# A change to a kernel

A Trainium2 kernel in Tile. Each change is traced through the code before it is run; then its result is given, and at the end why.

## The inputs

From the reference program:

~~~python
D_MODEL = 1024
BATCH = 1
SEQ = 1024
DEPTH = 2
N_MIXERS = 2
HEAD_DIM_A = 64
DIL_GROUPS = ((128, 1), (512, 4), (2048, 16))
HEADS_PER_GROUP_A = 6
N_HEADS_A = HEADS_PER_GROUP_A * len(DIL_GROUPS)
WIDTH_A = N_HEADS_A * HEAD_DIM_A
N_BUCKETS = 32
T5_MAX_DISTANCE = 1024
N_HEADS_B = 16
QK_NOPE_DIM = 64
QK_ROPE_DIM = 32
V_HEAD_DIM = 64
Q_LORA_RANK = 256
KV_LORA_RANK = 128
WIDTH_B = N_HEADS_B * V_HEAD_DIM
IN_B = Q_LORA_RANK + KV_LORA_RANK + QK_ROPE_DIM + WIDTH_B
ROPE_THETA = 10000.0
Q_BLOCK = 128
DEPTH_A = (DEPTH + N_MIXERS - 1) // N_MIXERS
DEPTH_B = DEPTH // N_MIXERS
DEEPNORM_ALPHA = (2.0 * DEPTH) ** 0.25
DEEPNORM_BETA = (8.0 * DEPTH) ** -0.25
LN_EPS = 1e-5
RMS_EPS = 1e-6
NEG_INF = -1e30
DA_HEADS = 4
DA_QK_DIM = 64
DA_V_DIM = 2 * DA_QK_DIM
DA_ROT_DIM = DA_QK_DIM // 4
ROPE_THETA_2 = 500000.0
RET_HEADS = 4
RET_QK_DIM = 32
RET_V_DIM = 2 * RET_QK_DIM
RET_THETA = 10000.0
RET_CHUNK = 128
POOL_GROUPS = 4
POOL_DIM = 64
IN_WIDTH = 2560
D_FF = 2816
def setup_inputs(seed=0):
    out = dict(first_inputs(seed))
    for name, value in second_inputs(seed + 1).items():
        if name != "x":
            out[name + "_2"] = value
    return out
def setup_inputs(seed=0):
    import zlib
    import numpy as np
    out = dict(_drawn_inputs(seed))
    spreads = {}
    factors = {'rel_bias': 8.0, 'ada_b': 8.0, 'b_q_norm': 8.0, 'b_w_uq': 7.866, 'b_kv_norm': 8.0}
    for name, (base, spread) in spreads.items():
        noise = np.random.default_rng([zlib.crc32(name.encode()), seed]).standard_normal(out[name].shape)
        drawn = base * np.exp(spread * noise) if base else spread * noise
        out[name] = __import__('jax').numpy.asarray(drawn.astype(out[name].dtype))
    for name, factor in factors.items():
        out[name] = (out[name] * factor).astype(out[name].dtype)
    return out
~~~

## The kernel

This version passes the check below. Parts that the changes do not touch are left out, as marked.

~~~python
import itertools
import math
from contextlib import ExitStack, contextmanager
import numpy as np
import concourse.bass as bass
import concourse.bacc as bacc
import concourse.tile as tile
from concourse import bass_utils, mybir
from concourse.masks import make_identity
F32 = mybir.dt.float32
F32R = mybir.dt.float32r
I32 = mybir.dt.int32
AF = mybir.ActivationFunctionType
OP = mybir.AluOpType
# ... lines 15 to 17 left out
P = 128
S = 1024
D = 1024
NT = 8
KT = 8
NEG = -1e30
WA = 1152
DILS = (1, 4, 16)
ALPHA = 4.0 ** 0.25
HB = 16
IN_B = 1440
DFF = 2816
NCT = DFF // P
def host_constants():
# ... lines 32 to 34 left out
    for g, dil in enumerate(DILS):
        for i in range(512):
            off = i - 255
            if abs(off) > 64:
                oh[32, g, i] = 1.0
                continue
# ... lines 41 to 86 left out
class UT:
    def __init__(self, k, name):
        self.hi = [k.ut.tile([P, 4, KT, P], F32R, tag=f"uh{h}", name=f"uh{h}_{name}") for h in range(2)]
        self.lo = [k.ut.tile([P, 4, KT, P], F32R, tag=f"ul{h}", name=f"ul{h}_{name}") for h in range(2)]
    def rhs(self, part, half, kt):
        return (self.hi if part == 0 else self.lo)[half][:, :, kt, :]
    def lhs(self, part, t, kt):
        return (self.hi if part == 0 else self.lo)[t // 4][:, t % 4, kt, :]
class Pools:
    def __init__(self, rest, tags):
        self.rest, self.tags = rest, tags
    def tile(self, shape, dtype, **kw):
        return self.tags.get(kw.get("tag"), self.rest).tile(shape, dtype, **kw)
class TagPool:
    def __init__(self, k, ctx, name, bufs, side):
        self.k, self.ctx, self.name, self.bufs, self.side, self.pools = k, ctx, name, bufs, side, {}
    def reserve(self, *tags):
        for t in tags:
            self.pools[t] = self.k.pool(self.ctx, f"{self.name}_{t}", bufs=self.bufs, side=self.side)
    def tile(self, shape, dtype, **kw):
        t = kw.get("tag") or kw["name"]
        if t.startswith("dconst"):
            return self.pools["dconst"].tile(shape, dtype, **kw)
        if t not in self.pools:
            self.reserve(t)
        return self.pools[t].tile(shape, dtype, **kw)
PASSES = ((1, 0), (0, 0), (0, 1))
class Kern:
    def __init__(self, nc, tc, ins, out):
# ... lines 116 to 118 left out
        self.pin = False
        self.ps = Pools(None, {})
    def mm(self, *args, **kw):
        ins = self.nc.tensor.matmul(*args, **kw)
        if self.pin:
            self.tc.keep_in_program_order(ins)
    def tr(self, *args):
        ins = self.nc.tensor.transpose(*args)
        if self.pin:
            self.tc.keep_in_program_order(ins)
    def nm(self, s):
        self.n += 1
        return f"{s}_{self.n}"
    def pool(self, ctx, name, bufs=1, space=None, side="left"):
        kw = {} if space is None else {"space": space}
# ... lines 134 to 136 left out
    def tags(self, ctx, name, bufs=1, side="left"):
# ... lines 138 to 142 left out
    def pp(self, tag, bufs, shape=None):
        return self.ps.tile(shape or [P, 512], F32, tag=tag, bufs=bufs, name=self.nm(tag))
    def raw(self, shape=None):
        return self.wr.tile(shape or [P, 1024], F32, tag="wr", bufs=5, name=self.nm("wr"))
    def split(self, hi, lo, src, scale=None):
        nc = self.nc
        if scale is None:
# ... lines 150 to 154 left out
    def wsplit(self, hi, lo, raw, eng=None, cut=1):
        self.nc.vector.tensor_copy(hi, raw)
        n = hi.shape[-1] // cut
        for c in range(cut):
            cs = slice(c * n, (c + 1) * n)
            (eng or self.nc.gpsimd).tensor_tensor(lo[..., cs], raw[..., cs], hi[..., cs].bitcast(F32), OP.subtract)
    def bcast_load(self, dst, row):
        self.nc.sync.dma_start(dst, row.partition_broadcast(P))
    def load_w(self, pool, w, c0, n, kts=KT, tag="w", bufs=None, dve=0, cut=1):
        nc = self.nc
        step = min(kts, max(1, 1024 // n))
        res = []
        kw = {} if bufs is None else {"bufs": bufs}
        for k0 in range(0, kts, step):
            m = min(step, kts - k0)
            r = self.raw([P, step, n])
            nc.sync.dma_start(r[:, :m], w[k0 * P:(k0 + m) * P, c0:c0 + n].rearrange("(k p) n -> p k n", p=P))
            hi = pool.tile([P, step, n], F32R, tag=tag + "h", name=self.nm(tag + "h"), **kw)
            lo = pool.tile([P, step, n], F32R, tag=tag + "l", name=self.nm(tag + "l"), **kw)
            eng = nc.vector if dve and (k0 // step) % dve == 0 else nc.gpsimd
            self.wsplit(hi[:, :m], lo[:, :m], r[:, :m], eng, cut)
            res += [(hi[:, j], lo[:, j]) for j in range(m)]
        return res
    def gemm_T(self, w, ut, out, cols=slice(0, P)):
# ... lines 179 to 190 stand in the diff
        for kt in range(kts):
            for a, b in PASSES:
                self.mm(ps, lhs(b, kt), w[kt][a][:, cols], start=(m == 0), stop=(m == 3 * kts - 1))
                m += 1
    def transposes(self, dst, src, n):
        for k in range(n):
            self.tr(dst[:, k], src[:, k * P:(k + 1) * P], self.ident)
    def to_T(self, src, ut, t):
        for h in range(2):
            ps = self.pp("t", 2, [P, 4, P])
            self.transposes(ps, src[:, h * 512:(h + 1) * 512], 4)
            ks = slice(h * 4, h * 4 + 4)
            self.split(ut.hi[t // 4][:, t % 4, ks], ut.lo[t // 4][:, t % 4, ks], ps)
    def rsqrt(self, y, v, pool, src=None, mul=1.0, eps=0.0):
        nc = self.nc
        t = pool.tile(list(v.shape), F32, tag="rs", bufs=4, name=self.nm("rs"))
        yi = y.bitcast(I32)
        if src is not None:
            nc.vector.tensor_scalar(v, src, mul, eps, OP.mult, OP.add)
        nc.vector.tensor_scalar(yi, v.bitcast(I32), 1, None, OP.arith_shift_right)
        if v.shape[-1] == 1 and len(v.shape) == 2:
            m = pool.tile(list(v.shape), F32, tag="rs2", bufs=4, name=self.nm("rs"))
            nc.vector.tensor_scalar(m, v, -0.5, None, OP.mult)
            nc.vector.tensor_scalar(yi, yi, -1, 0x5F3759DF, OP.mult, OP.add)
            for _ in range(3):
                nc.vector.scalar_tensor_tensor(t, y, y, m, OP.mult, OP.mult)
                nc.vector.scalar_tensor_tensor(y, t, 1.5, y, OP.add, OP.mult)
            return
        nc.vector.tensor_scalar(yi, yi, -1, 0x5F3759DF, OP.mult, OP.add)
        for _ in range(3):
            nc.vector.tensor_tensor(t, y, y, OP.mult)
            nc.vector.scalar_tensor_tensor(t, t, -0.5, v, OP.mult, OP.mult)
            nc.vector.scalar_tensor_tensor(y, t, 1.5, y, OP.add, OP.mult)
    def silu2(self, out, src, tmp):
        self.nc.scalar.activation(tmp, src, AF.Tanh, scale=0.5)
        self.nc.vector.scalar_tensor_tensor(out, tmp, 1.0, src, OP.add, OP.mult)
# ... lines 227 to 234 left out
    def setup(self, ctx):
# ... lines 236 to 238 left out
        self.ut = self.pool(ctx, "ut")
        self.dr = self.pool(ctx, "dram", space=DRAM)
        self.ident = self.cp.tile([P, P], F32, name="ident")
        make_identity(nc, self.ident)
        self.xs = [self.dr.tile([S, D], F32, name=f"xs{j}") for j in range(2)]
        self.modd = self.dr.tile([4, 1024], F32, name="modd")
    def transposed_columns(self, dst, rows_ap, nrow, pool):
        nc = self.nc
        t = pool.tile([nrow, P], F32, tag="tc", bufs=2, name=self.nm("tc"))
        nc.sync.dma_start(t, rows_ap)
        ps = self.pp("t", 2)
        self.tr(ps[:, :nrow], t, self.ident[:nrow, :nrow])
        nc.vector.tensor_copy(dst, ps[:, :nrow])
    def phase_A(self, x_in):
        nc, i = self.nc, self.i
        with ExitStack() as ctx:
            self.wp = self.tags(ctx, "wp", bufs=3)
            ut = UT(self, "a")
            cs = self.cp.tile([P, KT], F32, name="cs")
            tvd = self.dr.tile([18, 512], F32, name="tvd")
            tbd = self.dr.tile([18, P, 512], F32, name="tbd")
            with ExitStack() as c0:
                tp = self.tags(c0, "a0", side="right")
                self.psum(c0, "txm")
                c8 = tp.tile([P, KT], F32, name="c8")
                self.transposed_columns(c8, i["c"].rearrange("o (k p) -> (o k) p", p=P), KT, tp)
                self.silu2(cs, c8, cs)
                nc.vector.tensor_scalar(cs, cs, 0.5, None, OP.mult)
                xT = tp.tile([P, KT, S], F32, name="xT")
# ... lines 268 to 278 left out
                self.ones = self.cp.tile([P, 1], F32, name="ones")
                nc.vector.memset(self.ones, 1.0)
                mc = tp.tile([P, 16], F32, name="mc")
                self.transposed_columns(mc, i["ada_b"][0, 0:2048].rearrange("(k p) -> k p", p=P), 16, tp)
                nc.vector.tensor_scalar(mc[:, 8:], mc[:, 8:], 1.0, None, OP.add)
                cz = tp.tile([P, KT + 1, 256], F32, name="cz")
                nc.gpsimd.memset(cz, 0.0)
                for kt in range(KT + 1):
                    nc.gpsimd.tensor_copy(cz[:, kt, ::17], (cs[:, kt:kt + 1] if kt < KT else self.ones).to_broadcast([P, 16]))
                acc = tp.tile([P, 2, 1024], F32, name="acc")
                mp = self.pp("m", 1, [16, P])
                self.ready[0] = self.load_w(self.wp, i["a_w_in"][0], 0, P)
                def add_rows(j, kt, src, start=False, stop=False):
                    for q in range(8):
                        c = j * 8 + q
                        self.mm(mp, cz[:, kt, c * 16:c * 16 + 16], src[:, q * P:(q + 1) * P],
                                         start=start and c == 0, stop=stop and c == 15)
                KD = 6
                for kt in range(KT):
                    for j in range(2):
                        r = self.raw()
                        nc.sync.dma_start(r, i["ada_w"][0, kt * P:(kt + 1) * P, j * 1024:(j + 1) * 1024])
                        if kt >= KD:
                            add_rows(j, kt, r, kt == KD)
                        elif kt == 0:
                            nc.vector.tensor_scalar(acc[:, j], r, cs[:, 0:1], None, OP.mult)
                        else:
                            nc.vector.scalar_tensor_tensor(acc[:, j], r, cs[:, kt:kt + 1], acc[:, j], OP.mult, OP.add)
                for j in range(2):
                    add_rows(j, KT, acc[:, j], stop=True)
                row = tp.tile([16, P], F32, name="row")
                nc.vector.tensor_copy(row, mp)
                mt = self.pp("t", 2)
                self.tr(mt[:, :16], row, self.ident[:16, :16])
                nc.vector.tensor_tensor(mc, mc, mt[:, :16], OP.add)
                for kt in range(KT):
                    xm = tp.tile([P, S], F32, tag="xt", bufs=4, name=self.nm("xm"))
                    nc.vector.tensor_scalar(xm, xT[:, kt], mc[:, 8 + kt:9 + kt], mc[:, kt:kt + 1], OP.mult, OP.add)
                    for h in range(2):
                        hs = slice(h * 512, (h + 1) * 512)
# ... lines 319 to 328 left out
                tvs = []
                for g in range(3):
                    ps = self.pp("x", 4)
                    self.mm(ps[:6, :], rb[:, g * 6:(g + 1) * 6], oh[:, g, :], start=True, stop=True)
                    tvs.append(tp.tile([6, 512], F32, tag="tv", bufs=3, name=self.nm("tv")))
                    nc.vector.tensor_copy(tvs[g], ps[:6, :])
                for g in range(3):
                    nc.sync.dma_start(tvd[g * 6:(g + 1) * 6, :], tvs[g])
                    nc.sync.dma_start(tbd[g * 6:(g + 1) * 6],
                                      tvd[g * 6:(g + 1) * 6, None, :].to_broadcast([6, P, 512]))
            self.psum(ctx, "tg")
            c1 = ExitStack()
            self.psum(c1, "", "so")
            ag = self.tags(ctx, "ag")
            lp = Pools(self.tags(c1, "al", side="right"), {t: ag for t in ("sg", "wb", "xs", "o")})
            yT = self.dr.tile([WA, S], F32, name="yTa")
            std = self.dr.tile([3, S, 12], F32, name="std")
            wtd = self.dr.tile([3, 3, 2, S], F32, name="wtd")
            parts = [([3 * g + hp for g in range(3)], yT.rearrange("(g h p) n -> h g p n", g=3, p=P)[hp])
# ... lines 348 to 405 stand in the diff
        nc = self.nc
        c0 = g * 384 + hp * P
        w = self.load_w(self.wp, w_in, 3 * WA + c0, P)
# ... lines 409 to 459 stand in the diff
        c0 = g * 384 + hp * P
        def perm(ap):
            return ap.rearrange("p (i d) -> p d i", d=dil)
        def flat(ap):
            return ap.rearrange("p (d i) -> p d i", d=dil)
        hl = S // dil // 2
        halves = [slice(0, hl), slice(hl, 2 * hl)]
        out = res[hp * 3 + g] = []
        def project(wc, evac):
# ... lines 469 to 477 stand in the diff
                out.append((t, None))
                copy = nc.scalar.copy if nme == "q" else nc.vector.tensor_copy
                yield from project(wc, lambda h, ps: copy(flat(t)[:, :, halves[h]], ps))
            else:
                hi = lp.tile([P, S], F32R, tag=nme + "h", bufs=2, name=self.nm(nme + "h"))
                lo = lp.tile([P, S], F32R, tag=nme + "l", bufs=2, name=self.nm(nme + "l"))
                out.append((hi, lo))
                yield from project(wc, lambda h, ps: self.split(flat(hi)[:, :, halves[h]], flat(lo)[:, :, halves[h]], ps))
        vt = lp.tile([P, S], F32, tag="vt", bufs=1, name=self.nm("vt"))
        yield from project(2 * WA, lambda h, ps: nc.scalar.copy(flat(vt)[:, :, halves[h]], ps))
        vh = lp.tile([P, NT, P], F32R, tag="vh", bufs=2, name=self.nm("vh"))
        vl = lp.tile([P, NT, P], F32R, tag="vl", bufs=2, name=self.nm("vl"))
        out.append((vh, vl))
        for h in range(2):
            tp = self.pp("t", 2, [P, 4, P])
            self.transposes(tp, vt[:, h * 512:(h + 1) * 512], 4)
            self.split(vh[:, h * 4:h * 4 + 4], vl[:, h * 4:h * 4 + 4], tp)
        yield
    def dil_batches(self, lp, hp, g, tbd, std, qkv, os):
# ... lines 497 to 499 left out
        def perm(ap):
            return ap.rearrange("p (i d) -> p d i", d=dil)
        def flat(ap):
            return ap.rearrange("p (d i) -> p d i", d=dil)
        o = os[hp, g] = lp.tile([P, S], F32, tag="o", bufs=3, name=self.nm("o"))
        class Head:
            def __init__(self, a):
                self.a, self.r0 = a, a * 64
                T = lp.tile([P, 384], F32, tag="T", bufs=2, name=kern.nm("T"))
                src = tbd[g * 6 + hp * 2 + a]
# ... lines 510 to 514 left out
                if g == 0:
                    bat.append((64, 128, [(0, 0, 64), (960, 896, 0)], [T[0:64, 128:256], T[0:64, 64:192]]))
                    for j0 in (1, 3, 5, 7):
                        js = [j for j in (j0, j0 + 1) if j < 8]
                        bat.append((128, 256, [(128 * j - 64, 128 * j - 128, 128 * j) for j in js], [T[:, 64:320]]))
                elif g == 1:
                    for qt in range(2):
                        bs = T[:, 128:384] if qt == 0 else T[:, 0:256]
                        for ph in (0, 2):
                            bat.append((128, 256, [(p * 256 + qt * P, p * 256, p * 256 + qt * P)
                                                   for p in (ph, ph + 1)], [bs]))
                else:
                    for j0 in (0, 4):
                        bat.append((128, 128, [(j * P, j * P, j * P) for j in range(j0, j0 + 4)], [T[:, 128:256]]))
# ... lines 529 to 532 left out
                self.jobs = []
                for n, b in enumerate(bat):
                    self.jobs.append(Job(self, col, n == len(bat) - 1, *b))
                    col += len(b[2])
            def finish(self):
# ... lines 538 to 542 left out
                else:
                    nc.scalar.mul(perm(orow), flat(ops[:64, :]), 0.5)
                for sidx, tl_ in ((0, nmx), (1, sm)):
                    c = a * 6 + g * 2 + sidx
                    dst = std[hp]
# ... lines 548 to 559 left out
        class Job:
# ... lines 561 to 563 left out
            def scores(self):
                rows, wd, tl, bias, col, hd = self.rows, self.wd, self.tl, self.bias, self.col, self.head
                (qh, ql), (kh, kl) = qkv[:2]
                rs = slice(hd.r0, hd.r0 + 64)
                nb = len(tl)
                sp = kern.pp("s", 2, [P, 512 // wd, wd])
                for j, (q0, k0, _) in enumerate(tl):
                    if g == 2:
                        kern.mm(sp[:rows, j, :], qh[rs, q0:q0 + rows], kh[rs, k0:k0 + wd], start=True, stop=True)
                    else:
                        for n, (x, y) in enumerate(((ql, kh), (qh, kh), (qh, kl))):
                            kern.mm(sp[:rows, j, :], x[rs, q0:q0 + rows], y[rs, k0:k0 + wd],
                                    start=(n == 0), stop=(n == 2))
                xs = self.xs = lp.tile([P, 512 // wd, wd], F32, tag="xs", bufs=3, name=kern.nm("xs"))
                if len(bias) == 1:
                    nc.vector.scalar_tensor_tensor(xs[:rows, :nb], sp[:rows, :nb], 0.125,
                                                   bias[0][:, None, :].to_broadcast([rows, nb, wd]),
                                                   OP.mult, OP.add)
                else:
                    for j in range(nb):
                        nc.vector.scalar_tensor_tensor(xs[:rows, j], sp[:rows, j], 0.125, bias[j],
                                                       OP.mult, OP.add)
                nc.vector.tensor_reduce(hd.nmx[:rows, col:col + nb], xs[:rows, :nb], AX.X, OP.max, negate=True)
                for j in range(nb):
                    nc.scalar.activation(xs[:rows, j], xs[:rows, j], AF.Exp, bias=hd.nmx[:rows, col + j:col + j + 1],
                                         accum_out=hd.sm[:rows, col + j:col + j + 1])
            def transpose(self):
                rows, nb, nblk = self.rows, len(self.tl), self.nblk
                tp = kern.pp("t", 2, [P, 4, P])
                for j in range(nb):
                    for b in range(nblk):
                        kern.tr(tp[:, j * nblk + b, :rows], self.xs[:rows, j, b * P:(b + 1) * P],
                                kern.ident[:rows, :rows])
                self.ph = lp.tile([P, 4, P], F32R, tag="pth", bufs=2, name=kern.nm("pth"))
                self.pl = lp.tile([P, 4, P], F32R, tag="ptl", bufs=2, name=kern.nm("ptl"))
                m = nb * nblk
                kern.split(self.ph[:, :m, :rows], self.pl[:, :m, :rows], tp[:, :m, :rows])
            def values(self):
                hd, rows, nblk = self.head, self.rows, self.nblk
                vh, vl = qkv[2]
                if hd.ops is None:
                    hd.ops = kern.pp("o", 1, [P, 1024])
                vs = slice(hd.r0, hd.r0 + 64)
                for j, (q0, k0, op) in enumerate(self.tl):
                    n = 0
                    for b in range(nblk):
                        kb = k0 // P + b
                        for x, y in ((vl, self.ph), (vh, self.ph), (vh, self.pl)):
                            kern.mm(hd.ops[:64, op:op + rows], x[:, kb, vs], y[:, j * nblk + b, :rows],
                                    start=(n == 0), stop=(n == 3 * nblk - 1))
                            n += 1
                if self.last:
                    hd.finish()
# ... lines 617 to 628 stand in the diff
        nc.scalar.activation(e, e, AF.Exp)
        for g in range(3):
            nc.vector.tensor_tensor(z[:, :, :, g], e[:, :, :, g], st[:, :, :, g, 1], OP.mult)
        nc.vector.tensor_reduce(zz, z, AX.X, OP.add)
        nc.vector.reciprocal(zz, zz)
        for g in range(3):
            nc.vector.tensor_tensor(z[:, :, :, g], e[:, :, :, g], zz, OP.mult)
        for g in range(3):
            for a in range(2):
                nc.sync.dma_start(wtd[hp, g, a, :].rearrange("(t p) -> p t", p=P), z[:, :, a, g])
    def rope_pairs(self, eng, a, b, cos, sin, pool, shp):
        t = [pool.tile(shp, F32, tag=f"rp{j}", bufs=2, name=self.nm("rp")) for j in range(4)]
        eng.tensor_tensor(t[0], a, cos, OP.mult)
        eng.tensor_tensor(t[1], b, sin, OP.mult)
        eng.tensor_tensor(t[3], a, sin, OP.mult)
        eng.tensor_tensor(t[2], b, cos, OP.mult)
        eng.tensor_tensor(a, t[0], t[1], OP.subtract)
        eng.tensor_tensor(b, t[2], t[3], OP.add)
    def phase_B(self, ut):
        nc, i = self.nc, self.i
        w_in = i["b_w_in"][0]
        sgd = self.dr.tile([1024, S], F32, name="sgd")
        yT = self.dr.tile([1024, S], F32, name="yTb")
        rd = self.dr.tile([HB, S], F32, name="rdb")
        with ExitStack() as ctx:
# ... lines 654 to 656 left out
            lat = [rp.tile([P, 3, S], F32R, name=self.nm("lat")) for _ in range(2)]
            kbuf = [[kp.tile([96, S], F32R, name=self.nm("kb")) for _ in range(2)] for _ in range(4)]
            rope = kp.tile([P, NT, 2, 16], F32, name="rope32")
            nc.sync.dma_start(rope, i["k_rope32"])
            with ExitStack() as c1:
                gp = self.tags(c1, "b1g", bufs=2)
                c0 = ExitStack()
                lp = self.tags(c0, "b1", side="right")
# ... lines 665 to 668 left out
                w = self.load_w(lp, w_in, 0, 416, tag="wb", bufs=4)
                for t in range(NT):
                    ps = self.pp("n", 2)
                    self.gemm_N(ps[:, :416], w, slice(0, 416), lambda b, kt: ut.lhs(b, t, kt))
# ... lines 673 to 676 left out
                    for j, (a, n) in enumerate(((0, 256), (256, 128))):
                        nc.scalar.activation(junk[:, :n], ps[:, a:a + n], AF.Square, accum_out=ss[:, j:j + 1])
                        nc.vector.tensor_scalar(ss[:, j:j + 1], ss[:, j:j + 1], 1.0 / n, 1e-6, OP.mult, OP.add)
                    self.rsqrt(rr, ss, lp)
                    for j, (a, n) in enumerate(((0, 256), (256, 128))):
# ... lines 682 to 688 left out
                    self.tr(tp[:32, 3, :], c[:, 384:416], self.ident)
                    ts = slice(t * P, (t + 1) * P)
                    self.split(lat[0][:, :, ts], lat[1][:, :, ts], tp[:, :3])
                    self.split(kbuf[0][0][64:96, ts], kbuf[0][1][64:96, ts], tp[:32, 3])
                c0.close()
                for j in range(8):
                    ps = [self.pp("g", 4) for _ in range(2)]
                    self.gemm_T(self.load_w(gp, w_in, 416 + j * P, P), ut, ps)
                    sg = gp.tile([P, S], F32, tag="sg", bufs=1, name=self.nm("sg"))
                    for h in range(2):
                        th = gp.tile([P, 512], F32, tag="th", bufs=2, name=self.nm("th"))
                        self.silu2(sg[:, h * 512:(h + 1) * 512], ps[h], th)
                    nc.sync.dma_start(sgd[j * P:(j + 1) * P, :], sg)
# ... lines 702 to 704 left out
            yb = yT.rearrange("(k p) n -> k p n", p=P)
# ... lines 706 to 710 left out
            with ExitStack() as c2:
                tail = self.mla_heads(c2, cr, lat, kbuf, rope, sgd, yT, rd, begin_tail)
        return self.tail_finish(ct, tail, parts[1:], i["b_w_out"][0], self.xs[0], 1)
    def mla_heads(self, ctx, cr, lat, kbuf, rope, sgd, yT, rd, begin_tail):
        nc, i = self.nc, self.i
        lp = self.tags(ctx, "b2")
# ... lines 717 to 721 left out
        def quad_w(qd):
            wq = self.load_w(qp_, w_uq, qd * 384, 384, 2, tag="wq", dve=qd == 0)
            qr = qp_.tile([P, NT, 4, 96], F32, tag="qr", bufs=1, name=self.nm("qr"))
            r = self.raw([P, 4, 2, 64])
# ... lines 726 to 731 left out
        def quad_q(qd, t, ps):
            qr, _, _, wq = quad[qd]
            self.gemm_N(ps[:, :384], wq, slice(0, 384), lambda b, kt: lat[b][:, kt, t * P:(t + 1) * P], 2)
# ... lines 735 to 738 left out
        def quad_v(qd, t, ps):
            _, wv, vt, _ = quad[qd]
            ps = ps[:, :256].rearrange("p (h e) -> p h e", h=4)
            for n, (a, b) in enumerate(PASSES):
                self.mm(ps, lat[b][:, 2, t * P:(t + 1) * P], wv[a][:, 1], start=(n == 0), stop=(n == 2))
            self.split(vt[:, t, :, 0:64], vt[:, t, :, 64:128], ps)
        def pair_k(qd, pr, half):
            wv = quad[qd][1]
            hs = slice(half * 512, (half + 1) * 512)
            ps = self.pp("g", 1)
            for n, (a, b) in enumerate(PASSES):
                self.mm(ps, wv[a][:, 0, pr * 2:pr * 2 + 2], lat[b][:, 2, hs], start=(n == 0), stop=(n == 2))
# ... lines 751 to 753 left out
        def pair_o(j):
            sg = lp.tile([P, S], F32, tag="sgb", bufs=1, name=self.nm("sg"))
            nc.sync.dma_start(sg, sgd[j * P:(j + 1) * P, :])
            pair[j] = (sg, lp.tile([P, S], F32, tag="ob", bufs=2, name=self.nm("o")))
        def head_qT(head, h):
# ... lines 759 to 762 left out
            for t in range(4):
                self.tr(ps[:96, t, :], quad[head // 4][0][:, h * 4 + t, head % 4, :], self.ident)
            self.split(qh[:, h * 4:h * 4 + 4], ql[:, h * 4:h * 4 + 4], ps[:96], scale)
        stats, probs, outs, vps = {}, {}, {}, {}
        def scores(n):
# ... lines 768 to 773 left out
            for half in range(2):
                hs = slice(half * 512, (half + 1) * 512)
                for m, (x, y) in enumerate(((ql, kh), (qh, kh), (qh, kl))):
                    self.mm(sp[:, hs], x[:, t, :], y[:, hs], start=(m == 0), stop=(m == 2))
# ... lines 778 to 782 left out
        def transpose(n):
            qp = n // 2
            if n % 2 == 0:
                outs[qp] = self.ut.tile([P, 2, KT, 256], F32R, tag=("uh0", "ul0")[qp % 2], name=self.nm("pt"))
            pt, pe = outs[qp], probs.pop(n)
            qs = slice(n % 2 * P, (n % 2 + 1) * P)
            for h in range(2):
                tp = self.pp("t", 2, [P, 4, P])
                self.transposes(tp, pe[:, h * 512:(h + 1) * 512], 4)
                ks = slice(h * 4, h * 4 + 4)
                self.split(pt[:, 0, ks, qs], pt[:, 1, ks, qs], tp)
        def values(qp, part):
# ... lines 795 to 797 left out
            if part == 0:
                vps[0] = self.pp("v", 1)[:, :256]
            ps = vps[0]
            for k in range(part * 4, part * 4 + 4):
                if k == 0:
                    self.mm(ps, vt[:, k, hq, :], pt[:, 0, k, :], start=True, stop=False)
                self.mm(ps[:64], vt[:, k, hq, 0:64], pt[:, 1, k, :], start=False, stop=False)
                if k:
                    self.mm(ps, vt[:, k, hq, :], pt[:, 0, k, :], start=False, stop=(k == KT - 1))
            if part == 0:
# ... lines 808 to 810 left out
            qs = slice(qp % 4 * 256, (qp % 4 + 1) * 256)
            nc.vector.tensor_tensor(o[a * 64:(a + 1) * 64, qs], ps[:64], tmp, OP.add)
        def finish(head):
            sm = stats.pop(head)
# ... lines 815 to 817 left out
            if head % 2:
                j = head // 2
                sg, o = pair.pop(j)
                rb = self.raw()
                for b in range(2):
                    nc.sync.dma_start(rb[b * 64:(b + 1) * 64, :], rd[j * 2 + b].partition_broadcast(64))
                nc.gpsimd.tensor_tensor(sg, sg, rb, OP.mult)
                nc.gpsimd.tensor_tensor(o, o, sg, OP.mult)
                nc.sync.dma_start(yT[j * P:(j + 1) * P, :], o)
# ... lines 827 to 834 left out
        self.pin = True
        for n in range(NQ + 4):
# ... lines 837 to 843 left out
            more = head + 2 < HB and qd * 4 + 4 < HB
            if more and s == 0:
                quad_w(qd + 1)
            if more and 1 <= s < 9:
# ... lines 848 to 850 left out
            if more and 0 <= s < 8:
# ... lines 852 to 860 left out
            if more and s in (9, 10):
                pair_k(qd + 1, 0, s - 9)
            if more and s in (11, 12):
# ... lines 864 to 866 left out
        self.pin = False
        return tail
    def tail_weights(self, pool, w_out, kts, gate, eng):
        nc = self.nc
        w = {}
        for n, kt in enumerate(kts):
            r = self.raw()
            nc.sync.dma_start(r, w_out[kt * P:(kt + 1) * P, :])
            eng.tensor_tensor(r, r, gate, OP.mult)
            w[kt] = [pool.tile([P, D], F32R, tag="wo", bufs=2 * len(kts), name=self.nm("wo")) for _ in range(2)]
            self.wsplit(w[kt][0], w[kt][1], r, nc.vector if n % 2 and eng is nc.vector else None)
        return w
    def tail_begin(self, ctx, parts, w_out, layer, eng):
        pool = self.tags(ctx, "fe", side="right")
        if layer == 0:
            self.psum(ctx, "", "y")
        gate = self.raw()
        self.bcast_load(gate, self.modd[0] if layer == 0 else self.modd[3])
        w = self.tail_weights(pool, w_out, [k for ks, _ in parts for k in ks], gate, eng)
        return pool, gate, w, parts
    def tail_finish(self, ctx, early, late, w_out, x_res, layer):
        nc, i = self.nc, self.i
        ut = UT(self, f"n{layer}")
        xd = self.xs[layer]
        ep, gate, w, first = early
        with ctx:
            lp = self.tags(ctx, "ft")
            self.psum(ctx, "t", "y" if layer else "")
            w.update(self.tail_weights(lp, w_out, [k for ks, _ in late for k in ks], gate, nc.vector))
            kts = len(w)
            gb = lp.tile([P, 4 - layer, D], F32, name=self.nm("gb"))
            self.bcast_load(gb[:, 0], i["ln_g"][layer])
            self.bcast_load(gb[:, 1], i["ln_b"][layer])
            if layer == 0:
                self.bcast_load(gb[:, 2], self.modd[2])
                self.bcast_load(gb[:, 3], self.modd[1])
                tmp = lp.tile([P, D], F32, tag="z", bufs=1, name=self.nm("z"))
                nc.vector.tensor_tensor(tmp, gb[:, 1], gb[:, 2], OP.mult)
                nc.vector.tensor_tensor(gb[:, 3], gb[:, 3], tmp, OP.add)
# ... lines 906 to 908 left out
            for t in range(NT):
                xt = self.raw()
# ... lines 911 to 913 left out
                for pool, parts in ((ep, first), (lp, late)):
                    m = sum(len(ks) for ks, _ in parts)
                    b = 2 if pool is ep else 1
# ... lines 917 to 920 left out
                    for ks, rows in parts:
                        m = slice(c, c + len(ks))
                        nc.sync.dma_start(yr[:, m], rows[:, :, t * P:(t + 1) * P].rearrange("k p n -> p k n"))
                        nc.scalar.copy(yh[:, m], yr[:, m])
                        eng = nc.gpsimd if pool is ep and layer else nc.vector
                        eng.tensor_tensor(yl[:, m], yr[:, m], yh[:, m].bitcast(F32), OP.subtract)
                        for kt in ks:
                            for a, b in PASSES:
                                for h in range(2):
                                    hs = slice(h * 512, (h + 1) * 512)
                                    self.mm(ps[:, hs], (yh, yl)[b][:, c], w[kt][a][:, hs],
                                                     start=(n == 0), stop=(n == 3 * kts - 1))
# ... lines 933 to 935 left out
                nc.vector.scalar_tensor_tensor(z, xt, ALPHA, ps, OP.mult, OP.add)
                st = lp.tile([P, 2, 6], F32, tag="bn", bufs=2, name=self.nm("bn"))
                for h in range(2):
                    nc.vector.bn_stats(st[:, h, :], z[:, h * 512:(h + 1) * 512])
                mv = lp.tile([P, 2], F32, tag="mv", bufs=2, name=self.nm("mv"))
                nc.vector.bn_aggr(mv, st)
# ... lines 942 to 944 left out
                if layer == 0:
# ... lines 946 to 950 left out
                if layer == 0:
                    nc.vector.tensor_tensor(u, z, gb[:, 2], OP.mult)
                    nc.vector.tensor_tensor(u, u, gb[:, 3], OP.add)
                    nc.gpsimd.tensor_tensor(xt, z, gb[:, 0], OP.mult)
                    nc.gpsimd.tensor_tensor(xt, xt, gb[:, 1], OP.add)
                else:
                    nc.vector.tensor_tensor(xt, z, gb[:, 0], OP.mult)
                    nc.vector.tensor_tensor(xt, xt, gb[:, 1], OP.add)
# ... lines 959 to 963 left out
    def phase_mix(self, l, ut, x_res):
        nc, i = self.nc, self.i
        w_in = i["w_in_2"][l]
        mixd = self.dr.tile([S, 1024], F32, name=f"mixd{l}")
        with ExitStack() as ctx:
            cw = ExitStack()
            wn = self.tags(cw, "wn", side="right")
            dp = self.tags(ctx, "dae")
            dp.reserve("dv0", "dv1", "dc", "rp0", "rp1", "rp2", "rp3", "dconst")
            self.psum(cw, "tg")
            c1 = ExitStack()
            self.psum(c1, "", "xsv")
            self.retention(self.tags(c1, "rt"), dp, wn, l, ut, w_in, mixd)
# ... lines 977 to 980 left out
            def begin_tail():
                w = self.load_w(wn, i["w_out_2"][l, 512:], 0, 1024, 3, bufs=3, cut=4)
                y0 = self.raw([P, 2, 512])
                nc.sync.dma_start(y0, mixd[:2 * P, 512:].rearrange("(t p) n -> p t n", p=P))
                raws = {}
                for kt in (7, 0):
                    raws[kt] = self.raw()
                    nc.sync.dma_start(raws[kt], i["w_out_2"][l, kt * P:(kt + 1) * P])
                return w, y0, raws, []
            def more_tail(early, t):
                _, y0, _, ys = early
# ... lines 992 to 995 left out
                ys.append((yy[:, 0], yy[:, 1]))
            early = self.diff_attention(dp, wn, l, ut, w_in, mixd, late_pool, begin_tail, more_tail)
        return self.mix_tail(cw, early, l, mixd, x_res)
    def pool_mixer(self, lp, us, pooled, sums, l, mixd):
# ... lines 1000 to 1009 left out
        for ti in range(2):
# ... lines 1011 to 1013 left out
            for j, w_ in enumerate((1, 2) if ti == 0 else (1, 2, 4, 8)):
                r0 = 64 if w_ == (2, 8)[ti] else 0
                nx = sums[:, ti, j % 2]
                nc.vector.tensor_tensor(nx[r0:, w_:], cur[r0:, w_:], cur[r0:, :S - w_], OP.add)
                nc.vector.tensor_copy(nx[r0:, :w_], cur[r0:, :w_])
                lev.append(nx)
                cur = nx
            po = pooled[:, ti]
            for h, sm in ((0, lev[-2]), (1, lev[-1])):
                rs = slice(h * 64, (h + 1) * 64)
# ... lines 1024 to 1035 left out
    def retention(self, lp, dp, wn, l, ut, w_in, mixd):
# ... lines 1037 to 1042 left out
        sg = lp.tile([P, NT, 256], F32, name="rsg")
# ... lines 1044 to 1071 left out
        for half in range(2):
# ... lines 1073 to 1079 left out
        for t in range(NT):
            th = lp.tile([P, 256], F32, tag="rth", bufs=2, name=self.nm("rth"))
# ... lines 1082 to 1096 left out
        for t in range(NT):
# ... lines 1098 to 1130 left out
            st = lp.tile([P, 4, 6], F32, tag="rbn", bufs=2, name=self.nm("rbn"))
# ... lines 1132 to 1147 left out
    def diff_attention(self, dp, wn, l, ut, w_in, mixd, late_pool, begin_tail, more_tail):
# ... lines 1149 to 1178 left out
        lp = late_pool()
        wq, raw_qk, qs, ks, ex, pt, oas = {}, {}, {}, {}, {}, {}, {}
        def load_qk(h):
            wq[h] = []
            for k0 in (0, 4):
                r = self.raw([P, 4, 256])
                for j in range(2):
                    c0 = j * 512 + h * P
# ... lines 1187 to 1222 left out
        def scores(n, m):
            h, t = divmod(n, NT)
            W = (t + 1) * P
# ... lines 1226 to 1232 left out
            for c0 in range(0, W, 512):
                c1 = min(W, c0 + 512)
                cs = slice(c0, c1)
# ... lines 1236 to 1240 left out
            es.append(lp.tile([P, S], F32, tag=f"de{m}", bufs=3 - 2 * m, name=self.nm("de")))
            nc.scalar.activation(es[m][:, :W], sp[:, :W], AF.Exp, bias=nm, accum_out=sm[:, m:m + 1])
            if m:
                nc.vector.reciprocal(rs[:, 0:2], sm)
                nc.vector.scalar_tensor_tensor(rs[:, 2:3], sm[:, 0:1], rs[:, 1:2], lam[:, 0:1], OP.mult, OP.mult)
                for c0 in range(0, W, 512):
                    cs = slice(c0, min(W, c0 + 512))
# ... lines 1248 to 1290 left out
        self.pin = True
# ... lines 1292 to 1314 left out
        self.pin = False
# ... lines 1316 to 1328 left out
    def mix_tail(self, ctx, early, l, mixd, x_res):
        nc, i = self.nc, self.i
        ut = UT(self, f"m{l}")
        w_early, _, raws, ys = early
        xd = self.dr.tile([S, D], F32, name=f"xm{l}")
        with ctx:
# ... lines 1335 to 1356 left out
            def product(ps, t, h):
                y = yy.pop((t, h))
                n = 0
                for kt in range(4 * h, 4 * h + 4):
                    for a, b in PASSES:
                        for c in range(2):
                            cs = slice(c * 512, (c + 1) * 512)
# ... lines 1364 to 1395 left out
    def phase_mlp(self, l, ut, x_res, last):
        nc, i = self.nc, self.i
        G = 2
        w_up, w_dn = i["w_up_2"][l], i["w_down_2"][l]
        xd = None if last else self.dr.tile([S, D], F32, name=f"xf{l}")
        with ExitStack() as ctx:
            self.wp = self.tags(ctx, "wpm", bufs=4, side="right")
            lp = self.tags(ctx, "ml")
            cw = self.cw[l]
            self.psum(ctx, "t", "g")
            y = lp.tile([P, NT, D], F32, tag="y", name=self.nm("yacc"))
            groups = [(g, G) for g in range(0, NCT - 4, G)] + [(NCT - 4, 4)]
            for g0, G in groups:
# ... lines 1409 to 1432 left out
                for t in range(NT):
                    for h in range(2):
                        cs = slice(h * 512, (h + 1) * 512)
# ... lines 1436 to 1491 left out
        ut, xd = k.phase_A(ins["x"][0])
# ... lines 1493 to 1495 left out
        ut, xd = k.phase_B(ut)
# ... lines 1497 to 1517 left out
~~~

## The check

Each version is built for the chip and then run in the instruction-level simulator with its race detector on. The run must end, and the outputs must be finite and agree with the reference within bounds. A version can fail by a data race, a semaphore race, a deadlock, NaN or inf, wrong values, a read of memory that it has not written, or a refusal by the build. The simulator fills memory that was never written with NaN and refuses most reads of bytes that still belong to an earlier tile. Tile gives a tile its slot at its first write; tiles of one tag take their slots in the order in which the code first writes them, while other ready work may be reordered; a deadlock over slots is found when the kernel is built.

## Change 1, to the kernel above

~~~diff
--- before.py
+++ after.py
@@ -179,12 +179,11 @@
         nc = self.nc
         for half in range(2):
             self.gemm_T_half(w, ut, half, out[half], cols)
-    def gemm_T_half(self, w, ut, half, ps, cols=slice(0, P)):
-        n = 0
-        for kt in range(KT):
-            for a, b in PASSES:
-                self.mm(ps, w[kt][a][:, cols], ut.rhs(b, half, kt), start=(n == 0), stop=(n == 3 * KT - 1))
-                n += 1
+    def gemm_T_half(self, w, ut, half, ps, cols=slice(0, P), kts=range(KT)):
+        for kt in kts:
+            for n, (a, b) in enumerate(PASSES):
+                self.mm(ps, w[kt][a][:, cols], ut.rhs(b, half, kt), start=(kt == 0 and n == 0),
+                        stop=(kt == KT - 1 and n == 2))
     def gemm_N(self, ps, w, cols, lhs, kts=KT):
         nc = self.nc
         m = 0
@@ -348,58 +347,56 @@
                      for hp in range(3)]
             w_in = i["a_w_in"][0]
             groups = [(hp, g) for hp in range(3) for g in range(3)]
-            qkv = {}
-            fills = {j: self.dil_project(lp, ut, w_in, *groups[j], qkv) for j in range(9)}
+            qkv, os = {}, {}
+            fills = [self.dil_project(lp, ut, w_in, *grp, qkv) for grp in groups]
+            gates = {grp: self.dil_gate(lp, ut, w_in, *grp, os, wtd, yT) for grp in groups}
+            self.pin = True
             for _ in fills[0]:
                 pass
-            mods = {0: (0, 2), 1: (1, 0), 2: (1, 1), 4: (1, 2)}
-            conv = self.load_conv(lp)
-            self.pin = True
-            os, pend = {}, []
-            def step(job):
+            mods = self.mod_jobs(lp, cs, ((0, 2), (1, 0), (1, 1), (1, 2)))
+            more, pend = [], []
+            def fill(n):
+                while n and more:
+                    if next(more[0], self) is self:
+                        more.pop(0)
+                    else:
+                        n -= 1
+            def step(job, n):
                 if job:
                     job.scores()
                 if pend:
                     pend[0].transpose()
-                yield
+                fill(n)
                 if pend:
                     pend.pop().values()
                 if job:
                     pend.append(job)
             for j, (hp, g) in enumerate(groups):
                 jobs = self.dil_batches(lp, hp, g, tbd, std, qkv[j], os)
-                more = [fills[j + 1]] if j < 8 else []
-                if hp and g == 0:
-                    more = [self.dil_gate(lp, ut, w_in, hp - 1, gg, os, wtd, yT) for gg in range(3)] + more
-                if j == 3:
-                    more.append(conv)
-                steps = {0: 7, 1: 7, 2: 7, 3: 21, 6: 13}.get(j, 7 if j < 8 else 0)
-                more = itertools.chain(*more)
+                more += [gates[hp - 1, gg] for gg in range(3)] if hp and g == 0 else []
+                more += [fills[j + 1]] if j < 8 else [gates[2, 0], gates[2, 1]]
+                pieces = 12 * (len(more)) + 1
                 done = 0
-                acc = self.mod_sum(lp, cs, *mods[j]) if j in mods else None
                 for m, job in enumerate(jobs):
+                    n = pieces * (m + 1) // len(jobs) - done
                     if m == 0 and hp and g == 0:
-                        for _ in step(job):
-                            pass
+                        step(job, 0)
                         self.dil_weights(lp, hp - 1, std, wtd)
-                        continue
-                    for _ in step(job):
-                        while done * len(jobs) < steps * (m + 1):
-                            next(more, None)
-                            done += 1
-                for _ in more:
-                    pass
-                if acc is not None:
-                    self.mod_row(lp, acc, *mods[j])
-            for _ in step(None):
-                pass
+                        fill(n)
+                    else:
+                        step(job, n)
+                    done += n
+                    next(mods, None)
+                if j < 8:
+                    fill(100)
+            step(None, 8)
             self.dil_weights(lp, 2, std, wtd)
             self.pin = False
             c1.close()
             ct = ExitStack()
             tail = self.tail_begin(ct, parts[:2], i["a_w_out"][0], 0, nc.vector)
             for g in range(3):
-                for _ in self.dil_gate(lp, ut, w_in, 2, g, os, wtd, yT):
+                for _ in gates[2, g]:
                     pass
         return self.tail_finish(ct, tail, parts[2:], i["a_w_out"][0], x_in, 0)
     def dil_gate(self, lp, ut, w_in, hp, g, os, wtd, yT):
@@ -409,51 +406,54 @@
         ps = [self.pp("g", 2) for _ in range(2)]
         sg = lp.tile([P, S], F32, tag="sg", bufs=2, name=self.nm("sg"))
         for h in range(2):
-            self.gemm_T_half(w, ut, h, ps[h])
-            th = lp.tile([P, 512], F32, tag="xs", bufs=3, name=self.nm("th"))
-            self.silu2(sg[:, h * 512:(h + 1) * 512], ps[h], th)
-            yield
+            for k0 in (0, 4):
+                self.gemm_T_half(w, ut, h, ps[h], kts=range(k0, k0 + 4))
+                if k0:
+                    th = lp.tile([P, 512], F32, tag="xs", bufs=3, name=self.nm("th"))
+                    self.silu2(sg[:, h * 512:(h + 1) * 512], ps[h], th)
+                yield
         wb = lp.tile([P, S], F32, tag="wb", bufs=1, name=self.nm("wb"))
         for a in range(2):
             nc.sync.dma_start(wb[a * 64:(a + 1) * 64, :], wtd[hp, g, a, :].partition_broadcast(64))
         nc.vector.tensor_tensor(sg, sg, wb, OP.mult)
         nc.gpsimd.tensor_tensor(sg, sg, os[hp, g], OP.mult)
         nc.sync.dma_start(yT[c0:c0 + P, :], sg)
-    def load_conv(self, lp):
-        i = self.i
+    def mod_jobs(self, lp, cs, jobs):
+        nc, i = self.nc, self.i
+        for slot, (layer, part) in enumerate(jobs):
+            acc = lp.tile([P, 1024], F32, tag="macc", name=self.nm("macc"))
+            for kt in range(KT):
+                r = self.raw()
+                nc.sync.dma_start(r, i["ada_w"][layer, kt * P:(kt + 1) * P, part * 1024:(part + 1) * 1024])
+                if kt == 0:
+                    nc.vector.tensor_scalar(acc, r, cs[:, 0:1], None, OP.mult)
+                else:
+                    nc.vector.scalar_tensor_tensor(acc, r, cs[:, kt:kt + 1], acc, OP.mult, OP.add)
+                yield
+            yield
+            ab = self.raw([1, 1024])
+            nc.sync.dma_start(ab, i["ada_b"][layer, None, part * 1024:(part + 1) * 1024])
+            for q in range(2):
+                qs = slice(q * 512, (q + 1) * 512)
+                ps = self.pp("t", 2)
+                self.mm(ps[:1], self.ones, acc[:, qs], start=True, stop=True)
+                if part == 1:
+                    nc.vector.scalar_tensor_tensor(ab[:, qs], ps[:1], 1.0, ab[:, qs], OP.add, OP.add)
+                else:
+                    nc.vector.tensor_tensor(ab[:, qs], ps[:1], ab[:, qs], OP.add)
+            nc.sync.dma_start(self.modd[slot, None, :], ab)
         self.cw = []
         for l in range(2):
             cw = self.cp.tile([P, 4, 2 * NCT], F32, name=f"cw{l}")
             self.cw.append(cw)
             for j in range(4):
                 row = i["conv_w_2"][l, j] if j < 3 else i["conv_b_2"][l]
-                self.transposed_columns(cw[:, j], row.rearrange("(c p) -> c p", p=P), 2 * NCT, lp)
+                t = self.raw([2 * NCT, P])
+                nc.sync.dma_start(t, row.rearrange("(c p) -> c p", p=P))
                 yield
-    def mod_sum(self, lp, cs, layer, part):
-        nc, i = self.nc, self.i
-        acc = lp.tile([P, 1024], F32, tag="wb", bufs=1, name=self.nm("macc"))
-        for kt in range(KT):
-            r = self.raw()
-            nc.sync.dma_start(r, i["ada_w"][layer, kt * P:(kt + 1) * P, part * 1024:(part + 1) * 1024])
-            if kt == 0:
-                nc.vector.tensor_scalar(acc, r, cs[:, 0:1], None, OP.mult)
-            else:
-                nc.vector.scalar_tensor_tensor(acc, r, cs[:, kt:kt + 1], acc, OP.mult, OP.add)
-        return acc
-    def mod_row(self, lp, acc, layer, part):
-        nc, i = self.nc, self.i
-        ab = lp.tile([1, 1024], F32, tag="sg", bufs=2, name=self.nm("mab"))
-        nc.sync.dma_start(ab, i["ada_b"][layer, None, part * 1024:(part + 1) * 1024])
-        for q in range(2):
-            qs = slice(q * 512, (q + 1) * 512)
-            ps = self.pp("t", 2)
-            self.mm(ps[:1], self.ones, acc[:, qs], start=True, stop=True)
-            if part == 1:
-                nc.vector.scalar_tensor_tensor(ab[:, qs], ps[:1], 1.0, ab[:, qs], OP.add, OP.add)
-            else:
-                nc.vector.tensor_tensor(ab[:, qs], ps[:1], ab[:, qs], OP.add)
-        slot = {(0, 2): 0, (1, 0): 1, (1, 1): 2, (1, 2): 3}[(layer, part)]
-        nc.sync.dma_start(self.modd[slot, None, :], ab)
+                ps = self.pp("t", 2)
+                self.tr(ps[:, :2 * NCT], t, self.ident[:2 * NCT, :2 * NCT])
+                nc.vector.tensor_copy(cw[:, j], ps[:, :2 * NCT])
     def dil_project(self, lp, ut, w_in, hp, g, res):
         nc = self.nc
         dil = DILS[g]
@@ -469,9 +469,11 @@
             w = self.ready.pop(wc + c0, None) or self.load_w(self.wp, w_in, wc + c0, P)
             for h in range(2):
                 ps = self.pp("g", 2)
-                self.gemm_T_half(w, ut, h, ps)
-                evac(h, perm(ps))
-                yield
+                for k0 in (0, 4):
+                    self.gemm_T_half(w, ut, h, ps, kts=range(k0, k0 + 4))
+                    if k0:
+                        evac(h, perm(ps))
+                    yield
         for nme, wc in (("q", 0), ("k", WA)):
             if g == 2:
                 t = lp.tile([P, S], F32, tag=nme + "h", bufs=2, name=self.nm(nme + "f"))
@@ -617,12 +619,11 @@
         return [job for a in range(2) for job in Head(a).jobs]
     def dil_weights(self, lp, hp, std, wtd):
         nc = self.nc
-        st = lp.tile([P, NT, 2, 3, 2], F32, tag="st", bufs=1, name=self.nm("st"))
+        wb = lp.tile([P, S], F32, tag="wb", bufs=1, name=self.nm("st"))
+        st = wb[:, 0:96].rearrange("p (t a g s) -> p t a g s", t=NT, a=2, g=3)
         nc.sync.dma_start(st, std[hp].rearrange("(t p) (a g s) -> p t a g s", p=P, a=2, g=3))
-        mn = lp.tile([P, NT, 2], F32, tag="st1", bufs=1, name=self.nm("st1"))
-        e = lp.tile([P, NT, 2, 3], F32, tag="st2", bufs=1, name=self.nm("st2"))
-        z = lp.tile([P, NT, 2, 3], F32, tag="st3", bufs=1, name=self.nm("st3"))
-        zz = lp.tile([P, NT, 2], F32, tag="st4", bufs=1, name=self.nm("st4"))
+        mn, zz = (wb[:, c:c + 16].rearrange("p (t a) -> p t a", a=2) for c in (96, 112))
+        e, z = (wb[:, c:c + 48].rearrange("p (t a g) -> p t a g", a=2, g=3) for c in (128, 176))
         nc.vector.tensor_reduce(mn, st[:, :, :, :, 0], AX.X, OP.min)
         for g in range(3):
             nc.vector.tensor_tensor(e[:, :, :, g], mn, st[:, :, :, g, 0], OP.subtract)
~~~

### Trace

1. The diff, hunk by hunk.
- `gemm_T_half` gains `kts`; `start` and `stop` are now keyed on `kt`. PSUM tag "g".
- `phase_A` loop: all projection and gate generators are made up front; `more` becomes a list drained by `fill(n)`; `mods` is one generator; `step` becomes a plain function; the pacing is `pieces = 12 * (len(more)) + 1`.
- `dil_gate`: four yields in place of two. Tags sg, xs, wb, and a read of DRAM `wtd`.
- `mod_jobs` merges `mod_sum`, `mod_row` and `load_conv`. New tag macc; tag wr through `raw`; PSUM tag "t".
- `dil_project.project`: half-contraction pieces, one yield each.
- `dil_weights`: five small tiles become views of one `wb` tile.

2. Does a split accumulation still start and stop once? Take kts 0..3: at kt=0, n=0 `start` is true, and the other 11 matmuls have neither flag. With kts 4..7, kt=7, n=2 has `stop`. Over the two calls there are 24 matmuls, one start and one stop, into one `ps` tile. Other matmuls that come between pieces use tags "s", "t" and "o", which are other live PSUM tiles. The Trainium skill states that a first-matmul flag clears bits over its own 2 KiB bank and the quadrants written, so a group in another bank keeps its sum. The full-range call from `gemm_T` keeps the old flags.

3. Are the views in `dil_weights` disjoint? `st` is columns 0:96 (8·2·3·2 = 96), `mn` 96:112, `zz` 112:128 (16 each, 8·2), `e` 128:176 and `z` 176:224 (48 each, 8·2·3). There is no overlap, and 224 is below 1024. All are fp32 in SBUF, as the former tiles were.

4. Does `mod_jobs` finish? Per modulation job it yields 8 + 1 = 9 times, so 36 for four, then 8 for the convolution rows: 44 yields, with a 45th `next` for the tail. Jobs per head are 5 for g=0 (1 plus 4), 4 for g=1 and 2 for g=2; with two heads that is 10, 8 and 4, or 22 per hp and 66 in all. `next(mods, None)` runs 66 times, so `modd` and `self.cw` are complete before `tail_begin`. The slots follow `enumerate` over ((0,2),(1,0),(1,1),(1,2)), the same 0 to 3 as the old dictionary. `self.ones` is written earlier by `nc.vector.memset(self.ones, 1.0)`.

5. Can the raw tile held over a yield starve tag wr? In the convolution part `t = self.raw([2 * NCT, P])` is filled, then a yield, then transposed at the next `next`. One job later is at most a few `raw` loads from `load_w` (one per weight, because step is min(8, 1024 // 128) = 8), against 5 slots. Shape [44, 128] fits, and `ident[:44, :44]` matches the transpose. The old macc used wb and now has its own 4 KiB tag in `al`, while st, st1 to st4 go away; the total cannot be formed from the printed lines.

6. Is `qkv[j]` complete before group j? `dil_project` yields 4 for each of q, k and v, plus one, which makes 13. At j=0, `more` is [fills[1]], pieces = 13; the 10 jobs take 13 nexts, then `fill(100)` takes the closing `next`, which returns `self` and pops. At j=3, `more` is three gates and fills[4], 12 + 13 = 25 yields; pieces = 49, and `fill(100)` drains any remainder. So `qkv[j + 1]` is filled before `dil_batches` reads it.

7. Is `wtd` written before a gate reads it, at j=3? At m=0: `step(job, 0)` issues no fill, but pops the pending last job of (0,2), whose `values` calls `finish`. Then `self.dil_weights(lp, hp - 1, std, wtd)` writes `wtd[0]`, and only then `fill(n)` starts the gates. The gate's read stands after its writer in trace order, so Tile orders the pair. j=6 repeats this for `wtd[1]`.

8. The same question at j=8, which is (hp, g) = (2, 2). `fill(100)` at j=7 left `more` empty. The first term adds nothing, since g is 2; the second adds `[gates[2, 0], gates[2, 1]]`. Then pieces = 12·2 + 1 = 25 and len(jobs) = 4. At m=0, n = 25·1 // 4 − 0 = 6, and `step(job, 6)` calls `fill(6)`.

9. `fill(6)` by hand: `gates[2, 0]` yields at (h, k0) = (0,0), (0,4), (1,0), (1,4), leaving n = 2. `while n and more` goes round again; the fifth `next` resumes after the last yield and runs the tail: the `wb` tile, then `nc.sync.dma_start(wb[...], wtd[hp, g, a, :].partition_broadcast(64))` with hp=2, g=0, the two multiplies, and the store to `yT`. The generator ends, `next` returns `self`, and the gate is popped. Two pieces of `gates[2, 1]` follow. At m=1, n = 12 − 6 = 6: two more pieces, then its tail reads `wtd[2, 1]`.

10. Has anything written `wtd[2]` by then? The printed writer is in `dil_weights`: `nc.sync.dma_start(wtd[hp, g, a, :]...)`. Its calls are with `hp - 1`, which is 0 at j=3 and 1 at j=6, and `self.dil_weights(lp, 2, std, wtd)` after the loop and after `step(None, 8)`. So the rows `wtd[2, 0]` and `wtd[2, 1]` have no writer ahead of the read. At j=3 and j=6 the gate tails in the fill were harmless because the weights were already there.

11. Could reordering cure it? The later write of `wtd[2]` becomes a write after a read in Tile's tracking, so it is placed behind the gate's load; no schedule brings the data first. The size of `wtd`, [3, 3, 2, S], gives hp=2 its own bytes, so the read finds memory never written, not an old hp. The final `for _ in gates[2, g]` finds gates 0 and 1 exhausted and cannot redo them.

12. Does the early tail make a slot cycle instead? The gate's `wb` is freed by its own multiply; `sg` waits for `os[2, 0]`, finished during j=7; `os[2, 1]` is finished by the pending `values` at j=8, m=0, ahead of the second gate's tail at m=1. No instruction there waits on the later `dil_weights`.

13. Weighing: the accumulation split, views, modulation queue and earlier gates hold. The reads of `wtd[2, 0]` and `wtd[2, 1]` ahead of their only writer are certain on every schedule. The likely report is a read of unwritten memory; NaN carried through `sg` and `yT` into the output is the same fault's second face.

Verdict before the run: it reads memory that it has not written, or goes out of bounds (chance of passing: 4 in 100).

### Result

The version produced NaN or inf.

~~~text
NonfiniteError: wtd_475 has 65536 nan elements, 100%
~~~

## Trying a fix

Step 10 found it: wtd[2, 0] and wtd[2, 1] are read ahead of dil_weights(lp, 2, std, wtd). The message's 65536 nan elements in wtd_475 are one such broadcast, 64 partitions of S = 1024. A repair must hold back only the tails of those two gates.

~~~diff
--- before.py
+++ after.py
@@ -375,5 +375,5 @@
                 jobs = self.dil_batches(lp, hp, g, tbd, std, qkv[j], os)
                 more += [gates[hp - 1, gg] for gg in range(3)] if hp and g == 0 else []
-                more += [fills[j + 1]] if j < 8 else [gates[2, 0], gates[2, 1]]
+                more += [fills[j + 1]] if j < 8 else [itertools.islice(gates[2, gg], 4) for gg in range(2)]
                 pieces = 12 * (len(more)) + 1
                 done = 0
~~~

Each slice ends after its gate's four yields without resuming the generator, so the final loop runs both tails after wtd[2] is written. The eight pieces are drained by m=1. Both sg slots are now held across dil_weights, but gates[2, 2] takes its sg only after the first gate's tail, and wb stays free. Those tails use ag tags, which outlive c1. Left-out lines that use sg, or an unseen numeric fault, remain the small risk. Chance of passing: 88 in 100.

The patched version passed the check.

The pass confirms that holding back the two tails removes the NaN, and that the space and slots suffice; the patched version was not run on a chip. This cures the fault: the loads of `wtd[2, 0]` and `wtd[2, 1]` now follow `dil_weights`, while their matmuls stay in the fill. Only the early tails are given up. `pieces` is still 25 for eight real pieces, so `more` is empty before `step(None, 8)`, whose `fill(8)` draws nothing: a pacing slip.

## Why change 1 failed

The rule comes from the code: a gate's tail may be issued only after the `dil_weights` call that writes its rows of `wtd`. Before the change, the hp = 2 gates were fresh `dil_gate` calls in the final loop, after `self.dil_weights(lp, 2, std, wtd)`, and that placement protected them. On a chip the gate would multiply by whatever those DRAM bytes held, so the result would likely be wrong too (not run).

The trace in hindsight. Steps 8 to 10 decided it, and they hold. The forecast of the report was off: step 13 and the verdict put a read of unwritten memory first, while the run was classed as NaN or inf, which step 13 had named as the second face of the same fault. Step 13 looked for that NaN in the output, but the message names `wtd` itself. Step 5 left the space total open because lines are left out; that the failing version was built and ran as far as `wtd`, and that the patched version passed, settles it.

To carry over. When generators that end in a consuming tail are pulled earlier to fill slack, count the `next` calls up to the code after the last yield, and check that the writer of every tensor read there has already been issued.
